# Start-up split of the second memory-KV weight chunk, relocation of one conv output-projection rounding from ScalarE to GpSimd, and reordered FFN block sums

A Trainium2 kernel in raw Bass, reviewed for correctness before it was run.

## The reference

~~~python
import jax, jax.numpy as jnp
from jax import lax
import numpy as np
D_MODEL = 1024
BATCH = 1
SEQ = 512
DEPTH = 2
N_MEM = 256
N_MIXERS = 2
N_GLA = (DEPTH + 1) // 2
N_CONV = DEPTH // 2
GLA_HEADS = 4
GLA_DK = 128
GLA_DV = 256
GLA_QK = GLA_HEADS * GLA_DK
GLA_V = GLA_HEADS * GLA_DV
GLA_GATE_RANK = 16
GLA_GATE_NORM = 16.0
GLA_CHUNK = 64
CONV_CH = D_MODEL
CONV_WIDTH = 31
MEM_HEADS = 4
MEM_DH = 128
MEM_W = MEM_HEADS * MEM_DH
D_FF = 2816
ALPHA = (2 * DEPTH) ** 0.25
BETA = (8 * DEPTH) ** -0.25
LN_EPS = 1e-5
RMS_EPS = 1e-6
GLA_IN = 2 * GLA_QK + 2 * GLA_V + GLA_GATE_RANK + MEM_W
GLA_OUT_IN = GLA_V + MEM_W
CONV_IN = 2 * CONV_CH + MEM_W
CONV_OUT_IN = CONV_CH + MEM_W
kernel_name = "hybrid_gla_conformer_deepnorm_memory"
def layer_norm(x, g, b):
    xf = x.astype(jnp.float32)
    mu = jnp.mean(xf, -1, keepdims=True)
    var = jnp.mean(jnp.square(xf - mu), -1, keepdims=True)
    return ((xf - mu) * lax.rsqrt(var + LN_EPS) * g + b).astype(x.dtype)
def swiglu(x, w_gu, w_down):
    a, b = jnp.split(x @ w_gu, 2, axis=-1)
    return (jax.nn.silu(a) * b) @ w_down
def mem_attention(qm, mem, w_kv):
    B, S, _ = qm.shape
    k, v = jnp.split(mem @ w_kv, 2, axis=-1)
    q = qm.reshape(B, S, MEM_HEADS, MEM_DH)
    k = k.reshape(B, -1, MEM_HEADS, MEM_DH)
    v = v.reshape(B, -1, MEM_HEADS, MEM_DH)
    s = jnp.einsum('bshd,bmhd->bhsm', q, k).astype(jnp.float32) * (MEM_DH ** -0.5)
    p = jax.nn.softmax(s, axis=-1).astype(v.dtype)
    o = jnp.einsum('bhsm,bmhd->bshd', p, v)
    return o.reshape(B, S, MEM_W)
def gla_mix(h, w_gate2, b_gate, g_onorm):
    B, S, _ = h.shape
    N, C = S // GLA_CHUNK, GLA_CHUNK
    splits = [GLA_QK, 2 * GLA_QK, 2 * GLA_QK + GLA_V, 2 * GLA_QK + 2 * GLA_V,
              2 * GLA_QK + 2 * GLA_V + GLA_GATE_RANK]
    q, k, v, r, a, qm = jnp.split(h, splits, axis=-1)
    f32 = jnp.float32
    lg = jax.nn.log_sigmoid((a @ w_gate2 + b_gate).astype(f32)) / GLA_GATE_NORM
    def chunks(t, d):
        return t.astype(f32).reshape(B, N, C, GLA_HEADS, d).transpose(1, 0, 3, 2, 4)
    qc = chunks(q, GLA_DK) * (GLA_DK ** -0.5)
    kc = chunks(k, GLA_DK)
    vc = chunks(v, GLA_DV)
    bcum = jnp.cumsum(chunks(lg, GLA_DK), axis=3)
    b_last = bcum[:, :, :, -1, :]
    qe = qc * jnp.exp(bcum)
    ke = kc * jnp.exp(-bcum)
    kd = kc * jnp.exp(b_last[:, :, :, None, :] - bcum)
    causal = jnp.tril(jnp.ones((C, C), dtype=bool))
    att = jnp.where(causal, jnp.einsum('nbhid,nbhjd->nbhij', qe, ke), 0.0)
    o_intra = jnp.einsum('nbhij,nbhje->nbhie', att, vc)
    def step(state, inp):
        qe_n, kd_n, v_n, bl_n = inp
        o = jnp.einsum('bhcd,bhde->bhce', qe_n, state)
        state = state * jnp.exp(bl_n)[..., None] + jnp.einsum('bhcd,bhce->bhde', kd_n, v_n)
        return state, o
    s0 = jnp.zeros((B, GLA_HEADS, GLA_DK, GLA_DV), f32)
    _, o_inter = lax.scan(step, s0, (qe, kd, vc, b_last))
    o = (o_intra + o_inter).transpose(1, 0, 3, 2, 4).reshape(B, S, GLA_HEADS, GLA_DV)
    o = o * lax.rsqrt(jnp.mean(jnp.square(o), -1, keepdims=True) + RMS_EPS) * g_onorm
    o = o.reshape(B, S, GLA_V) * jax.nn.silu(r.astype(f32))
    return o.astype(h.dtype), qm
def conv_mix(h, w_dw, b_dw, ln_g, ln_b):
    a, gt, qm = jnp.split(h, [CONV_CH, 2 * CONV_CH], axis=-1)
    u = a * jax.nn.sigmoid(gt)
    u = lax.conv_general_dilated(
        u, w_dw[:, None, :], window_strides=(1,), padding=[(CONV_WIDTH - 1, 0)],
        dimension_numbers=('NWC', 'WIO', 'NWC'), feature_group_count=CONV_CH) + b_dw
    u = jax.nn.silu(layer_norm(u, ln_g, ln_b))
    return u, qm
def setup_inputs(seed: int = 0) -> dict:
    key = jax.random.key(seed)
    ks = jax.random.split(key, 20)
    nrm = lambda k, shape, s: jax.random.normal(k, shape, jnp.float32) * s
    return {
        "x": nrm(ks[0], (BATCH, SEQ, D_MODEL), 1.0),
        "mem": nrm(ks[1], (BATCH, N_MEM, D_MODEL), 1.0),
        "ln_g": 1.0 + nrm(ks[2], (DEPTH, 3, D_MODEL), 0.01),
        "ln_b": nrm(ks[3], (DEPTH, 3, D_MODEL), 0.01),
        "ffn1_w_gu": nrm(ks[4], (DEPTH, D_MODEL, 2 * D_FF), D_MODEL ** -0.5),
        "ffn1_w_down": nrm(ks[5], (DEPTH, D_FF, D_MODEL), BETA * D_FF ** -0.5),
        "ffn2_w_gu": nrm(ks[6], (DEPTH, D_MODEL, 2 * D_FF), D_MODEL ** -0.5),
        "ffn2_w_down": nrm(ks[7], (DEPTH, D_FF, D_MODEL), BETA * D_FF ** -0.5),
        "mem_w_kv": nrm(ks[8], (DEPTH, D_MODEL, 2 * MEM_W), D_MODEL ** -0.5),
        "gla_w_in": nrm(ks[9], (N_GLA, D_MODEL, GLA_IN), D_MODEL ** -0.5),
        "gla_w_gate2": nrm(ks[10], (N_GLA, GLA_GATE_RANK, GLA_QK), GLA_GATE_RANK ** -0.5),
        "gla_b_gate": nrm(ks[11], (N_GLA, GLA_QK), 0.01),
        "gla_g_onorm": 1.0 + nrm(ks[12], (N_GLA, GLA_DV), 0.01),
        "gla_w_out": nrm(ks[13], (N_GLA, GLA_OUT_IN, D_MODEL), BETA * GLA_OUT_IN ** -0.5),
        "conv_w_in": nrm(ks[14], (N_CONV, D_MODEL, CONV_IN), D_MODEL ** -0.5),
        "conv_w_dw": nrm(ks[15], (N_CONV, CONV_WIDTH, CONV_CH), CONV_WIDTH ** -0.5),
        "conv_b_dw": nrm(ks[16], (N_CONV, CONV_CH), 0.01),
        "conv_ln_g": 1.0 + nrm(ks[17], (N_CONV, CONV_CH), 0.01),
        "conv_ln_b": nrm(ks[18], (N_CONV, CONV_CH), 0.01),
        "conv_w_out": nrm(ks[19], (N_CONV, CONV_OUT_IN, D_MODEL), BETA * CONV_OUT_IN ** -0.5),
    }
def reference(x, mem, ln_g, ln_b, ffn1_w_gu, ffn1_w_down, ffn2_w_gu, ffn2_w_down, mem_w_kv,
              gla_w_in, gla_w_gate2, gla_b_gate, gla_g_onorm, gla_w_out,
              conv_w_in, conv_w_dw, conv_b_dw, conv_ln_g, conv_ln_b, conv_w_out):
    for i in range(DEPTH):
        j = i // N_MIXERS
        x = layer_norm(ALPHA * x + 0.5 * swiglu(x, ffn1_w_gu[i], ffn1_w_down[i]), ln_g[i, 0], ln_b[i, 0])
        if i % N_MIXERS == 0:
            y, qm = gla_mix(x @ gla_w_in[j], gla_w_gate2[j], gla_b_gate[j], gla_g_onorm[j])
            w_out = gla_w_out[j]
        else:
            y, qm = conv_mix(x @ conv_w_in[j], conv_w_dw[j], conv_b_dw[j], conv_ln_g[j], conv_ln_b[j])
            w_out = conv_w_out[j]
        m = mem_attention(qm, mem, mem_w_kv[i])
        x = layer_norm(ALPHA * x + jnp.concatenate([y, m], axis=-1) @ w_out, ln_g[i, 1], ln_b[i, 1])
        x = layer_norm(ALPHA * x + 0.5 * swiglu(x, ffn2_w_gu[i], ffn2_w_down[i]), ln_g[i, 2], ln_b[i, 2])
    return x
_drawn_inputs = setup_inputs
def setup_inputs(seed=0):
    import zlib
    import numpy as np
    out = dict(_drawn_inputs(seed))
    spreads = {}
    factors = {'gla_w_gate2': 3.108,
     'gla_b_gate': 24.252,
     'gla_g_onorm': 55.629,
     'conv_b_dw': 8.0,
     'conv_ln_g': 53.668,
     'conv_ln_b': 54.165,
     'mem': 3.328,
     'mem_w_kv': 3.24}
    for name, (base, spread) in spreads.items():
        noise = np.random.default_rng([zlib.crc32(name.encode()), seed]).standard_normal(out[name].shape)
        drawn = base * np.exp(spread * noise) if base else spread * noise
        out[name] = __import__('jax').numpy.asarray(drawn.astype(out[name].dtype))
    for name, factor in factors.items():
        out[name] = (out[name] * factor).astype(out[name].dtype)
    return out
~~~

## The kernel before

This version passed the check below.

Parts that the change does not touch are left out, as marked.

~~~python
from contextlib import ExitStack
import concourse.bass as bass
from concourse import mybir
ALU = mybir.AluOpType
ACT = mybir.ActivationFunctionType
F32 = mybir.dt.float32
F32R = mybir.dt.float32r
I32 = mybir.dt.int32
AX_X = mybir.AxisListType.X
P = 128
SEQ = 512
D = 1024
DK = D // P
TB = SEQ // P
NMEM = 256
MB = NMEM // P
FF = 2816
FK = FF // P
HEADS = 4
DKH = 128
CHUNK = 64
NCH = SEQ // CHUNK
RANK = 16
WIDTH = 31
PAD = WIDTH - 1
DEPTH = 2
ALPHA = (2 * DEPTH) ** 0.25
LN_EPS = 1e-5
RMS_EPS = 1e-6
GATE_NORM = 16.0
MEM_SCALE = P ** -0.5
GLA_SCALE = DKH ** -0.5
OUT_K = 12
ALIGN = 112
ROW_G, ROW_B = 0, DEPTH * 3 * DK
ROW_BDW = 2 * ROW_B
ROW_CG, ROW_CB = ROW_BDW + DK, ROW_BDW + 2 * DK
ROW_GATE = ROW_BDW + 3 * DK
ROW_ONORM = ROW_GATE + HEADS
ROWS = ROW_ONORM + 2
KV_N = 0
N_FFN = FK + 16
FFN_N = [8, 70, 108, 168]
GLA_N, GLA_OUT_N = 46, 62
CONV_N, CONV_OUT_N = 146, 160
DIAG_N = CONV_N + 10
N_CHUNKS = 206
DOWN_K = [4, 4, 7, 7]
A_K, B_K = 4, 8
PE_C = 6
EARLY = 9
CONV_BLOCK = [0, 1, 2, 3, None, None, 6, 7, 4, 5]
TAP_BLOCK = [0, 2, 4]
GLU_BLOCK = [0, 1, 2, 3, 6, 7, 4, 5]
GLU_EVAC = [2, 4, 6, 8, 14, 16, 18, 20]
LATE = 3
TAPS_K = [8, 8, 7, 7]
PE_TAPS = sum(TAPS_K)
PLAIN = 2
PER_FFN = 2 * FK - 2 * PLAIN
SUMMED = FK - 2 * PLAIN
KEPT = 6
UP_BANKS = [(2, 3), (6, 7)]
LN_FFN = [0, 2, 3, 6]
LN_GLA_OUT, LN_CONV, LN_CONV_OUT = 1, 4, 5
LN_ROW = {0: 0, 1: 1, 2: 2, 3: 3, 5: 4, 6: 5}
HALVED = [6, 4, 6, 6, DK, 4, 6]
UNIT = [0, 2, 4, 6, 8, 9, 11]
HALF = SEQ // 2
def before(counts):
    return [sum(counts[:i]) for i in range(len(counts))]
Y_BASE = before(HALVED)
ACC_BASE = before([d - 1 for d in HALVED])
HALF_BASE = before([2 * (DK - d) for d in HALVED])
EVEN_BASE = before([6, 8, 6, 6, 0, 8, 6])
DOWN_BANKS = [(0, 1), (6, 7), (2, 3), ((0, 1), (6, 4))]
OUT_BANKS = [(0, 1), (2, 3), ((0, 1, 2, 3), (0, 1, 2, 3))]
FIN_BANK = [7, 6, 4, 7]
ROW_BANK = [(2, 3), (0, 1)]
LAST_ROWS = [(0, 0, 0, 4), (0, 1, 0, 4), (1, 0, 0, 4), (1, 1, 0, 2), (1, 1, 2, 2)]
# ... lines 81 to 91 left out
RES_BASE = [0, 16, 32, 48, 64, 64, 80]
RES_PER = 2
# ... lines 94 to 97 left out
def build(nc, a, out):
    kv_dram = nc.dram_tensor("kv_scratch", (DEPTH, P, 2048), F32, kind="Internal").ap()
    diag_dram = nc.dram_tensor("diag_scratch", (len(TAPS_K), 2, P, 8, 2 * P), F32, kind="Internal").ap()
    lo_dram = nc.dram_tensor("lo_scratch", (EARLY, P, 8, 256), F32, kind="Internal").ap()
    with ExitStack() as ctx:
        def sem(name):
            return ctx.enter_context(nc.semaphore(name))
        def views(*specs):
            got = []
            with ExitStack() as part:
                for n, (name, shape, dt) in enumerate(specs):
                    got.append(part.enter_context(nc.sbuf_tensor(name, shape, dt)))
            return got
        def sb(name, shape, dt=F32):
            return ctx.enter_context(nc.sbuf_tensor(name, shape, dt))
# ... lines 113 to 175 left out
        Z_BANK = [6, 7, 5, 4]
        def r_act(k):
            return qm_g[:, k, :] if k < 4 else r_late[:, k, :]
        R_BANK = [(2, 3), (2, 3), (2, 3), (0, 1)]
# ... lines 180 to 189 left out
        bank = [ctx.enter_context(nc.psum_tensor(f"bank{i}", [P, SEQ], F32)) for i in range(8)]
# ... lines 191 to 194 left out
        T_SUM = [(x11, x12, x11), (x12, x12, x22), (x22, x22, x11), (x21, x21, x22)]
# ... lines 196 to 232 left out
                             "y_ready", "y_hi_done", "y_done", "gla_masks"))
        diag_built, diag_stored = sem("diag_built"), sem("diag_stored")
        diag_loaded = [sem("diag_loaded0"), sem("diag_loaded1")]
        early_loaded, early_hi_done, early_done, early_stored = (
            sem(n) for n in ("early_loaded", "early_hi_done", "early_done", "early_stored"))
        conv_lo_loaded = [sem("conv_lo_loaded0"), sem("conv_lo_loaded1")]
        w_sum, ex_hi_ready, ex_lo_ready, part_mm, part_done, t_sum, t_hi_ready, t_ready = (
            sem(n) for n in ("w_sum", "ex_hi_ready", "ex_lo_ready", "part_mm", "part_done", "t_sum", "t_hi_ready", "t_ready"))
        conv_evac, glu_done, taps_done, conv_pad, tap_split, cin_hi_done, cin_done = (
            sem(n) for n in ("conv_evac", "glu_done", "taps_done", "conv_pad", "tap_split",
                             "cin_hi_done", "cin_done"))
        fin_mm, fin_act, fin_dve, out_stored = (sem(n) for n in ("fin_mm", "fin_act", "fin_dve", "out_stored"))
        gain_loaded, fin_rows, rows_centred = (sem(n) for n in ("gain_loaded", "fin_rows", "rows_centred"))
        block = ctx.enter_context(nc.Block())
        @block.sync
        def _(sp):
            def load(n, s, src, free=None):
                if not isinstance(n, int) or n >= 2:
                    if free is None:
                        sp.wait_ge(lo_ready, n - 1)
                    else:
                        sp.wait_ge(hi_ready, free)
                sp.dma_start(raw[:, s, 0:src.shape[1], 0:src.shape[2]], src).then_inc(raw_loaded[s], 16)
            def cols(w, c0, width=256):
                return w[:, :, bass.ds(c0, width)]
            def ffn(f):
# ... lines 259 to 269 left out
                else:
# ... lines 271 to 279 left out
                    if f < 3:
                        gate_and_up(0)
                        gate_and_up(1)
                        gate_and_up(2)
                        sp.wait_ge(x_ready, x_base((LN_GLA_OUT, LN_FFN[1])[f - 1]) + DK)
                        early_load(0)
                        with sp.Fori(3, FK // 2) as i:
# ... lines 287 to 329 left out
                    src = (src.rearrange("l w (k p) -> (l w k) p", p=P) if len(src.shape) == 3
                           else src.rearrange("l (k p) -> (l k) p", p=P))
                    sp.dma_start(rows_in[r0:r0 + rows, :], src).then_inc(rows_loaded, 16)
                    r0 += rows
                sp.dma_start(dw_in[:, :], a["conv_w_dw"][0]).then_inc(rows_loaded, 16)
            mem = a["mem"][0].rearrange("(b p) d -> p b d", p=P)
            w0 = a["mem_w_kv"][0].rearrange("(k p) n -> p k n", p=P)
            for i in range(2):
                half = slice(4 * i, 4 * i + 4)
                sp.dma_start(mem_in[:, :, i * 512:(i + 1) * 512], mem[:, :, i * 512:(i + 1) * 512]).then_inc(mem_loaded[i], 16)
                sp.dma_start(raw[:, 0, half, :], w0[:, half, 0:256]).then_inc(raw_loaded[0] if i else first_loaded, 16)
            x_rows = a["x"][0].rearrange("(b p) d -> p b d", p=P)
            for n in range(1, 8):
                w = a["mem_w_kv"][n // 4].rearrange("(k p) n -> p k n", p=P)
                load(KV_N + n, n % 2, cols(w, n % 4 * 256))
                if n in (5, 6):
                    i = n - 5
                    sp.dma_start(xin[:, :, i * 512:(i + 1) * 512], x_rows[:, :, i * 512:(i + 1) * 512]).then_inc(x_loaded[i], 16)
            load_parameters()
            ffn(0)
            w = a["gla_w_in"][0].rearrange("(k p) n -> p k n", p=P)
            n = GLA_N
            load(n, 0, cols(w, 3088))
            load(n + 1, 1, cols(w, 3344))
            load(n + 2, 0, cols(w[:, 0:4, :], 3072, RANK))
            load(n + 3, 1, cols(w[:, 4:8, :], 3072, RANK))
            sp.wait_ge(x_ready, x_base(LN_FFN[0]) + DK)
            sp.wait_ge(kv_stored, 64)
            sp.dma_start(kv_of[0], kv_dram[0]).then_inc(kv_loaded, 16)
# ... lines 359 to 366 left out
            def conv_load(j, free=None):
# ... lines 368 to 370 left out
                if free is None:
                    sp.wait_ge(lo_ready, n + j - 1)
                else:
                    sp.wait_ge(hi_ready, free)
                c = CONV_BLOCK[j]
                for g in range(2):
                    sp.dma_start(raw[:, j % 2, :, g * P:(g + 1) * P],
                                 cols(w, g * D + c * P, P)).then_inc(raw_loaded[j % 2], 16)
            for j in range(4):
                conv_load(j)
            sp.wait_ge(x_ready, x_base(LN_FFN[2]) + DK)
            sp.dma_start(kv_of[1], kv_dram[1]).then_inc(kv_loaded, 16)
            sp.wait_ge(early_stored, 16 * (2 * EARLY + 1))
# ... lines 384 to 399 left out
            for name, tiles in (("ln_g", gain), ("ln_b", offset)):
                for j in range(2):
                    row = a[name][DEPTH - 1, 2, 512 * j:512 * j + 512]
                    sp.dma_start(tiles[j], row.partition_broadcast(P)).then_inc(gain_loaded, 16)
            to = out[0].rearrange("(b p) d -> p b d", p=P)
            for k in range(DK):
# ... lines 406 to 413 left out
        def _(pool):
            def split_lo(n, s, kc=8, width=256, after_dve=False):
                pool.wait_ge(hi_ready, n + 1)
                if after_dve:
                    pool.wait_ge(lo_ready, n)
                nc.gpsimd.tensor_tensor(wlo[:, s, 0:kc, 0:width], raw[:, s, 0:kc, 0:width],
                                        whi[:, s, 0:kc, 0:width].bitcast(F32), ALU.subtract).then_inc(lo_ready, 1)
            def spare_lo_parts(ln, n0):
                to = a_spare(ln)
                for i in range(2):
                    pool.wait_ge(hi_ready, n0 + 4 + i + 1)
                    pool.wait_ge(lo_ready, n0 + 4 + i)
                    nc.gpsimd.tensor_tensor(to[:, 1, A_K * i:A_K * i + A_K, :], raw[:, i, 0:A_K, :],
                                            to[:, 0, A_K * i:A_K * i + A_K, :].bitcast(F32), ALU.subtract).then_inc(lo_ready, 1)
            def lo_of(base, ks, tok, lo, hi):
                for k in ks:
                    pool.wait_ge(x_hi_ready, base + k + 1)
                    if base:
                        pool.wait_ge(affine_done, base - DK + k + 1)
# ... lines 433 to 443 left out
            def weight_sums(f, i, s):
                q = summed(f, i, s)
                pool.wait_ge(raw_loaded[s], 16 * (FFN_N[f] // 2 + (3 if f == 3 else 1) + i))
                if not isinstance(q, int) or q >= 2:
                    pool.wait_ge(ex_lo_ready, 2 * q - 2)
                w = raw[:, s, :, :]
                a11, a12, a21, a22 = w[:, 0:4, 0:P], w[:, 4:8, 0:P], w[:, 0:4, P:2 * P], w[:, 4:8, P:2 * P]
                nc.gpsimd.tensor_tensor(s12[s][:, 0], a21, a22, ALU.add).then_inc(w_sum, 1)
                pool.wait_ge(w_sum, 4 * q + 1)
                nc.gpsimd.tensor_tensor(s12[s][:, 1], s12[s][:, 0], a11, ALU.add).then_inc(w_sum, 1)
                nc.gpsimd.tensor_tensor(a21, a21, a11, ALU.add).then_inc(w_sum, 1)
                pool.wait_ge(w_sum, 4 * q + 2)
                if not isinstance(q, int) or q >= 1:
                    pool.wait_ge(ex_lo_ready, 2 * q - 1)
                nc.gpsimd.tensor_tensor(s4, a12, s12[s][:, 1], ALU.add).then_inc(w_sum, 1)
            def all_weight_sums(f):
                pool.wait_ge(t_ready, 4 * f + 4)
                with pool.Fori(PLAIN, FK // 2) as i:
                    weight_sums(f, i, 0)
                    weight_sums(f, i, 1)
            nc.gpsimd.memset(ones[:, :], 1.0).then_inc(consts, 1)
            nc.gpsimd.memset(ident[:, :], 0.0).then_inc(consts, 1)
            pool.wait_ge(consts, 2)
            nc.gpsimd.affine_select(out=ident[:, :], in_=ident[:, :], compare_op=ALU.not_equal, fill=1.0,
                                    base=0, pattern=[[-1, P]], channel_multiplier=1).then_inc(consts, 1)
            nc.gpsimd.memset(minus_half, -0.5).then_inc(consts, 1)
            lo_of(0, range(DK), slice(0, SEQ), xlo, xhi)
            pool.wait_ge(tap_split, 1)
            nc.gpsimd.tensor_tensor(w_tap_lo[:, :], w_dw[:, PE_C * WIDTH:(PE_C + 2) * WIDTH], w_tap_hi[:, :].bitcast(F32),
                                    ALU.subtract).then_inc(tap_split, 1)
            pool.wait_ge(tap_split, 2)
            def diagonal(i):
                g, kc = i // 2, TAPS_K[i // 2]
                if i:
                    pool.wait_ge(diag_stored, 16 * i)
                values = (w_tap_lo if i % 2 else w_tap_hi)[:, :].bitcast(F32).rearrange("p (t j) -> p j t", t=2)
                for t in range(2):
# ... lines 481 to 485 left out
            for i in range(PLAIN):
                diagonal(i)
            pool.wait_ge(t_ready, 4)
            for i in range(PLAIN, FK // 2):
                weight_sums(0, i, 0)
# ... lines 491 to 493 left out
            norm(LN_FFN[0])
            nc.gpsimd.memset(att_mask, 1.0).then_inc(gla_masks, 1)
            pool.wait_ge(gla_masks, 1)
            m = att_mask.rearrange("p (b i) -> p b i", b=TB)
            nc.gpsimd.affine_select(out=m, in_=m, compare_op=ALU.is_ge, fill=0.0, base=0,
                                    pattern=[[0, TB], [1, P]], channel_multiplier=-1).then_inc(gla_masks, 1)
            pool.wait_ge(gla_masks, 2)
            nc.gpsimd.memset(m[0:CHUNK, :, CHUNK:P], 0.0).then_inc(gla_masks, 1)
            for s in range(2):
                pool.wait_ge(hi_ready, GLA_N + 2 + s + 1)
                pool.wait_ge(lo_ready, GLA_N + 2 + s)
                nc.gpsimd.tensor_tensor(whi[:, s, 0:4, RANK:2 * RANK], raw[:, s, 0:4, 0:RANK],
                                        whi[:, s, 0:4, 0:RANK].bitcast(F32), ALU.subtract).then_inc(lo_ready, 1)
            split_lo(GLA_N + 5, 1, after_dve=True)
            with pool.Fori(1, 5) as i:
# ... lines 509 to 511 left out
            split_lo(GLA_N + 15, 1)
            pool.wait_ge(rms_var, 1)
            nc.gpsimd.tensor_tensor(rms_r, rms_v, minus_half, ALU.pow).then_inc(rms_rs, 1)
            split_lo(GLA_OUT_N, 0, A_K)
            split_lo(GLA_OUT_N + 1, 1, A_K)
            split_lo(GLA_OUT_N + 3, 1, B_K, after_dve=True)
            spare_lo_parts(LN_GLA_OUT, GLA_OUT_N)
            split_lo(GLA_OUT_N + 7, 1, B_K, after_dve=True)
            norm(LN_GLA_OUT)
            all_weight_sums(1)
            norm(LN_FFN[1])
            all_weight_sums(2)
            norm(LN_FFN[2])
            nc.gpsimd.memset(conv_in[:, :, 0:PAD], 0.0).then_inc(conv_pad, 1)
            rsqrt(LN_CONV, 0)
            pool.wait_ge(rstd_diag, UNIT[LN_CONV] + 1)
            split_lo(CONV_OUT_N + 2, 0, B_K, after_dve=True)
            pool.wait_ge(hi_ready, CONV_OUT_N + 4)
            pool.wait_ge(w_used, DIAG_N + len(TAPS_K))
            nc.gpsimd.tensor_tensor(b_lo_c[:, :, :], raw[:, 1, :, :], b_hi_c[:, :, :].bitcast(F32), ALU.subtract).then_inc(lo_ready, 1)
            spare_lo_parts(LN_CONV_OUT, CONV_OUT_N)
            split_lo(CONV_OUT_N + 7, 1, B_K, after_dve=True)
            norm(LN_CONV_OUT)
            all_weight_sums(3)
            rsqrt(LN_FFN[3], 0)
            rsqrt(LN_FFN[3], 1)
        @block.scalar
        def _(act):
            def split_hi(turn, s, kc=8, width=256, late=False, used=None):
                n = 2 * turn + s
                if isinstance(n, int) and n >= N_CHUNKS:
# ... lines 543 to 548 left out
                elif isinstance(n, int) and CONV_N <= n < DIAG_N:
                    loads += sum(c is not None for c in CONV_BLOCK[s:n - CONV_N + 1:2])
                act.wait_ge(raw_loaded[s], 16 * loads)
                nc.scalar.copy(whi[:, s, 0:kc, 0:width], raw[:, s, 0:kc, 0:width]).then_inc(hi_ready, 1)
            def extra_hi(f, i, s):
                q = summed(f, i, s)
# ... lines 555 to 565 left out
            def ffn_pair(f, i):
# ... lines 567 to 572 left out
                if by_sums:
                    for n, b in enumerate((0, 3, 2, 1)):
                        tok = slice(n % 2 * HALF, n % 2 * HALF + HALF)
                        nc.scalar.activation(act_out[n // 2][:, tok], bank[b][:, tok], ACT.Silu).then_inc(silu_done, 1)
                else:
                    for t in range(2):
                        nc.scalar.activation(act_out[t], bank[t][:, :], ACT.Silu).then_inc(silu_done, 1)
                if sums_next:
                    extra_hi(f, i + 1, 0)
# ... lines 582 to 655 left out
            def affine(ln, h, ks, hi, g_row, b_row, func=ACT.Identity):
                tok, done = tokens(ln, h), DK * (UNIT[ln] + h)
                def rounded(k):
                    act.wait_ge(affine_done, done + k + 1)
                    nc.scalar.copy(hi[:, k, tok], u[:, k, tok]).then_inc(x_hi_ready, 1)
                for k in ks:
                    act.wait_ge(normed, done + k + 1)
# ... lines 663 to 714 left out
            def probs_back(m, h):
# ... lines 716 to 718 left out
                if g:
                    act.wait_ge(mo_mm, g)
                nc.scalar.copy(probs_t[:, 0, :], bank[6][:, :]).then_inc(pt_evac, 1)
                if m == 1:
                    act.wait_ge(pt_mm, 2 * g + 2)
                    nc.scalar.copy(probs_t[:, 1, :], bank[7][:, :]).then_inc(pt_evac, 1)
            def mo_hi_copy(m, h):
                g = HEADS * m + h
                act.wait_ge(mo_mm, g + 1)
                nc.scalar.copy(mo_hi_of[m][:, h, :], bank[7][:, :]).then_inc(mo_hi_done, 1)
            def x_part(k0):
                for k in range(k0, k0 + 4):
                    act.wait_ge(tr_done, 1 + DK + k)
                    nc.scalar.copy(u[:, k, :], bank[4 + k % 4][:, :]).then_inc(tr_evac, 1)
                    act.wait_ge(tr_evac, 1 + k)
                    nc.scalar.copy(xhi[:, k, :], u[:, k, :]).then_inc(x_hi_ready, 1)
            for k in range(DK):
                act.wait_ge(tr_done, 1 + k)
                nc.scalar.copy(mem_hi[:, k, :], bank[4 + k % 4][:, 0:NMEM]).then_inc(mem_hi_ready, 1)
                if k == 3:
                    act.wait_ge(first_loaded, 16)
                    for i in (0, 2):
                        nc.scalar.copy(whi[:, 0, i:i + 2, :], raw[:, 0, i:i + 2, :]).then_inc(first_hi, 1)
                if k == 5:
                    act.wait_ge(raw_loaded[0], 16)
                    nc.scalar.copy(whi[:, 0, 4:8, :], raw[:, 0, 4:8, :]).then_inc(hi_ready, 1)
            split_hi(0, 1)
            for n in range(8):
                act.wait_ge(w_used, n + 1)
                split_hi(n // 2 + 1, n % 2)
                for t in range(2):
                    c = n % 4
                    to = kv_t[:, n // 4, 2 * c + t, :] if c < 2 else kv_v[:, n // 4, t, (c - 2) * 256:(c - 1) * 256]
                    nc.scalar.copy(to, bank[2 * (n % 2) + t][:, 0:NMEM]).then_inc(kv_evac, 1)
                if n in (4, 5):
                    x_part(4 * (n - 4))
                if n == 6:
                    act.wait_ge(tr_done, 2 * DK + 1)
                    nc.scalar.copy(prm[:, :], bank[4][:, 0:ROWS]).then_inc(tr_evac, 1)
# ... lines 758 to 833 left out
            def r_evac(j):
                act.wait_ge(w_used, GLA_N + 12 + j + 1)
                for t in range(2):
                    nc.scalar.activation(r_act(2 * j + t), bank[R_BANK[j][t]][:, :], ACT.Silu).then_inc(gla_evac, 1)
            kd_evac(0)
            mo_hi_copy(0, 3)
# ... lines 840 to 887 left out
            act.wait_ge(shift_ready, LN_CONV + 1)
            act.wait_ge(x_ready, x_base(LN_FFN[2]) + DK)
            for c in range(4, DK):
                nc.scalar.activation(u[:, c, :], shift, ACT.Identity, scale=-1.0,
# ... lines 892 to 911 left out
            squares(LN_CONV, 1)
            probs_back(1, 2)
            mo_hi_copy(1, 2)
            exps_of(1, 3)
            normalise(1, 3)
            split_hi(CONV_OUT_N // 2, 0, A_K)
            probs_back(1, 3)
            mo_hi_copy(1, 3)
            squares(LN_CONV, 2)
            split_hi(CONV_OUT_N // 2, 1, A_K)
            squares(LN_CONV, 3)
            split_hi(CONV_OUT_N // 2 + 1, 0, B_K)
            act.wait_ge(raw_loaded[1], 16 * (CONV_OUT_N // 2 + 4))
            act.wait_ge(mo_mm, 2 * HEADS)
            nc.scalar.copy(b_hi_c[:, :, :], raw[:, 1, :, :]).then_inc(hi_ready, 1)
            affine(LN_CONV, 0, range(DK), c_hi, ROW_CG, ROW_CB, ACT.Silu)
            out_proj(LN_CONV_OUT, CONV_OUT_N)
            ffn(3)
            ln = LN_FFN[3]
            def last_affine(h, *ks):
                affine(ln, h, ks, None, ROW_G + LN_ROW[ln] * DK, ROW_B + LN_ROW[ln] * DK)
            half_squares(ln, 0, range(6, DK))
            last_affine(0, 0, 1, 2, 3, 4)
            half_squares(ln, 1, range(6, DK))
            last_affine(0, 5, 6, 7)
            for i in range(4):
                act.wait_ge(fin_mm, i + 1)
# ... lines 939 to 941 left out
        def _(dve):
            def split_lo(n, s, kc=8, width=256):
                dve.wait_ge(hi_ready, n + 1)
                if not isinstance(n, int) or n:
                    dve.wait_ge(lo_ready, n)
                nc.vector.tensor_tensor(wlo[:, s, 0:kc, 0:width], raw[:, s, 0:kc, 0:width],
                                        whi[:, s, 0:kc, 0:width].bitcast(F32), ALU.subtract).then_inc(lo_ready, 1)
            def extra_lo(f, i, s):
                q = summed(f, i, s)
                dve.wait_ge(ex_hi_ready, 2 * q + 1)
                nc.vector.tensor_tensor(ex_lo[s][:, 2], s4, ex_hi[s][:, 2].bitcast(F32), ALU.subtract).then_inc(ex_lo_ready, 1)
                dve.wait_ge(ex_hi_ready, 2 * q + 2)
                nc.vector.tensor_tensor(ex_lo[s][:, 0:2], s12[s][:, :, :, :], ex_hi[s][:, 0:2].bitcast(F32),
                                        ALU.subtract).then_inc(ex_lo_ready, 1)
            def x_sums(f):
                base = x_base((None, LN_GLA_OUT, LN_FFN[1], LN_CONV_OUT)[f]) if f else 0
                for j, (to, plus, minus) in enumerate(T_SUM):
                    if f:
                        dve.wait_ge(x_hi_ready, base + (DK if j else DK // 2))
                        dve.wait_ge(x_ready, base + (0, DK // 2, DK, DK)[j])
                    else:
                        dve.wait_ge(x_ready, DK)
                    if j:
                        dve.wait_ge(t_sum, 4 * f + j)
                    nc.vector.tensor_tensor(to, plus, minus, ALU.subtract).then_inc(t_sum, 1)
            def x_sums_lo(f):
                for j, (to, _, _) in enumerate(T_SUM):
                    dve.wait_ge(t_hi_ready, 4 * f + j + 1)
                    nc.vector.tensor_tensor(t_lo[:, j], to, t_hi[:, j].bitcast(F32), ALU.subtract).then_inc(t_ready, 1)
            def h_lo_parts(f, ks):
                for k in ks:
                    dve.wait_ge(h_hi_done, FK * f + k + 1)
                    nc.vector.tensor_tensor(h_lo[:, k, :], hid[:, k, :], h_hi[:, k, :].bitcast(F32), ALU.subtract).then_inc(h_done, 1)
            def plain_pair(f, i):
                if i == 0:
                    x_sums(f)
                else:
                    x_sums_lo(f)
                split_lo(FFN_N[f] + 2 * i + 2, 0)
                if i + 1 == PLAIN:
                    extra_lo(f, i + 1, 0)
                if f + i == 0:
                    dve.wait_ge(kv_stored, 64)
                for t in range(2):
                    dve.wait_ge(w_used, FFN_N[f] + 2 * i + 2)
                    dve.wait_ge(silu_done, gated_by(f, i) + t + 1)
                    nc.vector.tensor_tensor(hid[:, 2 * i + t, :], act_out[t], bank[UP_BANKS[i][t]][:, :], ALU.mult).then_inc(mul_done, 1)
                if i + 1 < PLAIN:
                    split_lo(FFN_N[f] + 2 * i + 3, 1)
            def combine(f, i, g, step):
                q, b = summed(f, i, g), 4 * g
                r1, r5 = bank[b][:, 0:HALF], bank[b + 1][:, HALF:SEQ]
# ... lines 994 to 999 left out
                elif step == 2:
                    dve.wait_ge(part_done, 4 * q + 2)
                    nc.vector.scalar_tensor_tensor(out=r3, in0=r6, scalar=-1.0, in1=p5_copy[:, :], op0=ALU.mult,
                                                   op1=ALU.subtract).then_inc(part_done, 1)
                else:
                    nc.vector.tensor_tensor(r5, r6, p5_copy[:, :], ALU.add).then_inc(part_done, 1)
            def summed_pair(f, i):
# ... lines 1007 to 1012 left out
                if f in (1, 2):
                    dve.wait_ge(early_hi_done, EARLY * (f - 1) - 1 + i)
                    dve.wait_ge(early_stored, 16 * (EARLY * (f - 1) - 1 + i))
                    nc.vector.tensor_tensor(early_lo[:, :, :], early_raw[:, :, :], early_hi[:, :, :].bitcast(F32),
                                            ALU.subtract).then_inc(early_done, 1)
                for step in range(3):
                    combine(f, i, 1, step)
# ... lines 1020 to 1051 left out
            def take_shift(ln):
                dve.wait_ge(y_evac, Y_BASE[ln] + 1)
                dve.wait_ge(shift_ready, ln + 1)
                nc.vector.tensor_tensor(u[:, 0, :], u[:, 0, :], shift, ALU.subtract).then_inc(u0_ready, 1)
            def scaled_x(ln, d):
                res = RES_BASE[ln] + RES_PER * d
# ... lines 1058 to 1060 left out
                else:
                    nc.vector.scalar_tensor_tensor(out=u[:, d, :], in0=src[:, d, :], scalar=ALPHA, in1=shift,
                                                   op0=ALU.mult, op1=ALU.subtract).then_inc(res_done, 1)
                dve.wait_ge(res_done, res + 1)
                nc.vector.scalar_tensor_tensor(out=u[:, d, :], in0=xhi[:, d, :].bitcast(F32), scalar=ALPHA,
# ... lines 1066 to 1273 left out
            def probs_back(m, h):
# ... lines 1275 to 1277 left out
                if g:
                    dve.wait_ge(mo_mm, g)
                nc.vector.tensor_copy(probs_t[:, 1, :], bank[7][:, :]).then_inc(pt_evac, 1)
            def mo_lo_part(m, h):
                dve.wait_ge(mo_hi_done, HEADS * m + h + 1)
                nc.vector.tensor_tensor(mo_lo_of[m][:, h, :], bank[7][:, :], mo_hi_of[m][:, h, :].bitcast(F32),
                                        ALU.subtract).then_inc(mo_done, 1)
            def mem_low(ks):
                for k in ks:
                    dve.wait_ge(mem_hi_ready, k + 1)
                    nc.vector.tensor_tensor(mem_lo[:, k, :], bank[4 + k % 4][:, 0:NMEM], mem_hi[:, k, :].bitcast(F32),
                                            ALU.subtract).then_inc(mem_ready, 1)
            mem_low(range(4))
            for i in (0, 2):
                dve.wait_ge(first_hi, i // 2 + 1)
                nc.vector.tensor_tensor(wlo[:, 0, i:i + 2, :], raw[:, 0, i:i + 2, :], whi[:, 0, i:i + 2, :].bitcast(F32),
                                        ALU.subtract).then_inc(first_lo, 1)
            mem_low(range(4, 6))
            dve.wait_ge(hi_ready, 1)
            nc.vector.tensor_tensor(wlo[:, 0, 4:8, :], raw[:, 0, 4:8, :], whi[:, 0, 4:8, :].bitcast(F32),
                                    ALU.subtract).then_inc(lo_ready, 1)
            mem_low(range(6, 8))
            for n in range(1, 10):
                split_lo(n, n % 2)
            ffn(0)
            dve.wait_ge(x_ready, x_base(LN_FFN[0]) + DK)
            nc.vector.memset(reset, 1.0).then_inc(reset_done, 1)
            dve.wait_ge(reset_done, 1)
            nc.vector.memset(reset[:, 0:SEQ:CHUNK], 0.0).then_inc(gate_chain, 1)
            def gates():
                for h in range(HEADS):
                    dve.wait_ge(z_mm, h + 1)
                    nc.vector.tensor_scalar(bk[:, h, :], bank[Z_BANK[h]][:, :], prm[:, ROW_GATE + h:ROW_GATE + h + 1], None,
                                            ALU.add).then_inc(gate_in, 1)
                for h in range(HEADS):
                    dve.wait_ge(gate_in, h + 1)
                    dve.wait_ge(gate_act, 2 * HEADS + h + 1)
                    nc.vector.scalar_tensor_tensor(out=gate_exp[h], in0=bk[:, h, :], scalar=0.0, in1=gate_exp[h],
                                                   op0=ALU.min, op1=ALU.subtract).then_inc(gate_chain, 1)
                    dve.wait_ge(gate_chain, 2 * h + 2)
                    nc.vector.tensor_tensor_scan(bk[:, h, :], reset, gate_exp[h], 0.0, ALU.mult, ALU.add).then_inc(gate_chain, 1)
                dve.wait_ge(gate_chain, 2 * HEADS + 1)
            def decayed(h):
# ... lines 1321 to 1326 left out
                nc.vector.tensor_tensor(gate_t.rearrange("p (c s) -> p c s", s=CHUNK),
                                        b_h[:, :, CHUNK - 1:CHUNK].to_broadcast([P, NCH, CHUNK]), b_h,
                                        ALU.subtract).then_inc(prods, 1)
                dve.wait_ge(exps, 4 * h + 1)
                nc.vector.scalar_tensor_tensor(out=qkv[:, h, :], in0=qkv[:, h, :], scalar=GLA_SCALE, in1=exp_a,
# ... lines 1332 to 1513 left out
        def _(pe):
# ... lines 1515 to 1789 left out
            def outputs(m, h):
# ... lines 1791 to 1794 left out
                for j in range(MB):
                    last = nc.tensor.matmul(bank[7][:, :], v[:, j, h * P:(h + 1) * P], probs_t[:, j, :],
                                            start=(j == 0), stop=(j == MB - 1))
                last.then_inc(mo_mm, 1)
            def keep_busy(count):
                for _ in range(count):
# ... lines 1801 to 1823 left out
                    last.then_inc(tr_done, 1)
            def parameters():
                pe.wait_ge(rows_loaded, 16 * 8)
                pe.wait_ge(tr_evac, 5)
                nc.tensor.transpose(bank[4][:, 0:ROWS], rows_in[:, :], ident[0:ROWS, 0:ROWS]).then_inc(tr_done, 1)
                pe.wait_ge(tr_evac, 6)
                for k in range(DK):
                    last = nc.tensor.transpose(bank[5][:, k * WIDTH:(k + 1) * WIDTH], dw_in[:, k * P:(k + 1) * P],
                                               ident[0:WIDTH, 0:WIDTH])
                last.then_inc(tr_done, 1)
            keep_busy(2)
            for n in range(8):
                if n:
                    pe.wait_ge(lo_ready, n + 1)
                if n >= 2:
                    pe.wait_ge(kv_evac, 2 * (n - 1))
                if n % 4 < 2:
                    for k in range(DK):
                        if n == 0:
                            pe.wait_ge(mem_ready, k + 1)
                            if k < 4 and k % 2 == 0:
                                pe.wait_ge(first_lo, k // 2 + 1)
                            elif k == 4:
                                pe.wait_ge(lo_ready, 1)
                        for t in range(2):
                            last = mm3(bank[2 * (n % 2) + t][:, 0:NMEM], n % 2, k, t, mem_hi[:, k, :], mem_lo[:, k, :], k == 0, k == DK - 1)
                else:
                    for j in range(MB):
                        to, rows = bank[2 * (n % 2) + j][:, 0:256], slice(j * P, (j + 1) * P)
                        for k in range(DK):
                            nc.tensor.matmul(to, mem_hi[:, k, rows], whi[:, n % 2, k, :], start=(k == 0), stop=False)
                            nc.tensor.matmul(to, mem_hi[:, k, rows], wlo[:, n % 2, k, :], start=False, stop=False)
                            last = nc.tensor.matmul(to, mem_lo[:, k, rows], whi[:, n % 2, k, :], start=False, stop=(k == DK - 1))
                last.then_inc(w_used, 1)
                if n in (4, 5):
                    x_part(4 * (n - 4))
                if n == 6:
# ... lines 1861 to 1874 left out
            def values(j):
                pe.wait_ge(lo_ready, n0 + 4 + j + 1)
                for b in range(TB):
                    to = bank[2 * (j % 2) + b // 2][:, (b % 2) * 256:(b % 2) * 256 + 256]
# ... lines 1879 to 1885 left out
            def gates_of_r(first, count):
                for i in range(first, first + count):
                    j, k = divmod(i, DK)
                    if k == 0:
                        pe.wait_ge(lo_ready, n0 + 12 + j + 1)
                        if j < 3:
                            pe.wait_ge(gla_evac, 21 + 2 * j)
# ... lines 1893 to 1898 left out
            def low_rank():
                for s in range(2):
                    pe.wait_ge(lo_ready, n0 + 2 + s + 1)
                    for k in range(4):
                        both = (whi[:, s, k, 0:2 * RANK], xhi[:, 4 * s + k, :], bank[4][0:2 * RANK, :])
# ... lines 1904 to 2100 left out
_INS = ["x", "mem", "ln_g", "ln_b", "ffn1_w_gu", "ffn1_w_down", "ffn2_w_gu", "ffn2_w_down", "mem_w_kv",
        "gla_w_in", "gla_w_gate2", "gla_b_gate", "gla_g_onorm", "gla_w_out",
        "conv_w_in", "conv_w_dw", "conv_b_dw", "conv_ln_g", "conv_ln_b", "conv_w_out"]
def kernel(**inputs):
# ... lines 2105 to 2110 left out
    for name in _INS:
        x = _np.ascontiguousarray(inputs[name])
        arrays[f"in_{name}_dram"] = x
        aps[name] = nc.dram_tensor(f"in_{name}_dram", x.shape, _mybir.dt.from_np(x.dtype), kind="ExternalInput").ap()
    out = nc.dram_tensor("out_0_dram", (1, SEQ, D), _mybir.dt.float32, kind="ExternalOutput").ap()
# ... lines 2116 to 2119 left out
~~~

## The change

The change shortens three critical paths. The second memory key/value weight chunk is loaded, rounded and split in two halves, so TensorE can start on its first four K-blocks before the rest arrives. The high part of one conv output-projection chunk moves from ScalarE to GpSimd, and ScalarE uses the freed time to preload the Silu table before the conv layer-norm affine. In each FFN only two of the four block differences now come before the weight split that TensorE needs next, and the other two follow it.

~~~diff
--- before.py
+++ after.py
@@ -241,9 +241,11 @@
         conv_evac, glu_done, taps_done, conv_pad, tap_split, cin_hi_done, cin_done = (
             sem(n) for n in ("conv_evac", "glu_done", "taps_done", "conv_pad", "tap_split",
                              "cin_hi_done", "cin_done"))
         fin_mm, fin_act, fin_dve, out_stored = (sem(n) for n in ("fin_mm", "fin_act", "fin_dve", "out_stored"))
-        gain_loaded, fin_rows, rows_centred = (sem(n) for n in ("gain_loaded", "fin_rows", "rows_centred"))
+        gain_loaded, fin_rows, rows_centred, b_hi_done = (
+            sem(n) for n in ("gain_loaded", "fin_rows", "rows_centred", "b_hi_done"))
+        second_loaded, second_hi, second_lo = (sem(n) for n in ("second_loaded", "second_hi", "second_lo"))
         block = ctx.enter_context(nc.Block())
         @block.sync
         def _(sp):
             def load(n, s, src, free=None):
@@ -338,9 +340,11 @@
                 half = slice(4 * i, 4 * i + 4)
                 sp.dma_start(mem_in[:, :, i * 512:(i + 1) * 512], mem[:, :, i * 512:(i + 1) * 512]).then_inc(mem_loaded[i], 16)
                 sp.dma_start(raw[:, 0, half, :], w0[:, half, 0:256]).then_inc(raw_loaded[0] if i else first_loaded, 16)
             x_rows = a["x"][0].rearrange("(b p) d -> p b d", p=P)
-            for n in range(1, 8):
+            sp.dma_start(raw[:, 1, 0:4, :], w0[:, 0:4, 256:512]).then_inc(second_loaded, 16)
+            sp.dma_start(raw[:, 1, 4:8, :], w0[:, 4:8, 256:512]).then_inc(raw_loaded[1], 16)
+            for n in range(2, 8):
                 w = a["mem_w_kv"][n // 4].rearrange("(k p) n -> p k n", p=P)
                 load(KV_N + n, n % 2, cols(w, n % 4 * 256))
                 if n in (5, 6):
                     i = n - 5
@@ -525,9 +529,12 @@
             nc.gpsimd.memset(conv_in[:, :, 0:PAD], 0.0).then_inc(conv_pad, 1)
             rsqrt(LN_CONV, 0)
             pool.wait_ge(rstd_diag, UNIT[LN_CONV] + 1)
             split_lo(CONV_OUT_N + 2, 0, B_K, after_dve=True)
-            pool.wait_ge(hi_ready, CONV_OUT_N + 4)
+            pool.wait_ge(raw_loaded[1], 16 * (CONV_OUT_N // 2 + 4))
+            pool.wait_ge(mo_mm, 2 * HEADS)
+            nc.gpsimd.tensor_copy(b_hi_c[:, :, :], raw[:, 1, :, :]).then_inc(b_hi_done, 1)
+            pool.wait_ge(b_hi_done, 1)
             pool.wait_ge(w_used, DIAG_N + len(TAPS_K))
             nc.gpsimd.tensor_tensor(b_lo_c[:, :, :], raw[:, 1, :, :], b_hi_c[:, :, :].bitcast(F32), ALU.subtract).then_inc(lo_ready, 1)
             spare_lo_parts(LN_CONV_OUT, CONV_OUT_N)
             split_lo(CONV_OUT_N + 7, 1, B_K, after_dve=True)
@@ -741,9 +748,12 @@
                         nc.scalar.copy(whi[:, 0, i:i + 2, :], raw[:, 0, i:i + 2, :]).then_inc(first_hi, 1)
                 if k == 5:
                     act.wait_ge(raw_loaded[0], 16)
                     nc.scalar.copy(whi[:, 0, 4:8, :], raw[:, 0, 4:8, :]).then_inc(hi_ready, 1)
-            split_hi(0, 1)
+            act.wait_ge(second_loaded, 16)
+            nc.scalar.copy(whi[:, 1, 0:4, :], raw[:, 1, 0:4, :]).then_inc(second_hi, 1)
+            act.wait_ge(raw_loaded[1], 16)
+            nc.scalar.copy(whi[:, 1, 4:8, :], raw[:, 1, 4:8, :]).then_inc(hi_ready, 1)
             for n in range(8):
                 act.wait_ge(w_used, n + 1)
                 split_hi(n // 2 + 1, n % 2)
                 for t in range(2):
@@ -920,11 +930,10 @@
             squares(LN_CONV, 2)
             split_hi(CONV_OUT_N // 2, 1, A_K)
             squares(LN_CONV, 3)
             split_hi(CONV_OUT_N // 2 + 1, 0, B_K)
-            act.wait_ge(raw_loaded[1], 16 * (CONV_OUT_N // 2 + 4))
-            act.wait_ge(mo_mm, 2 * HEADS)
-            nc.scalar.copy(b_hi_c[:, :, :], raw[:, 1, :, :]).then_inc(hi_ready, 1)
+            act.sem_inc(hi_ready, 1)
+            nc.scalar.activation(tiny[:, 68:69], ones[:, 0:1], ACT.Silu)
             affine(LN_CONV, 0, range(DK), c_hi, ROW_CG, ROW_CB, ACT.Silu)
             out_proj(LN_CONV_OUT, CONV_OUT_N)
             ffn(3)
             ln = LN_FFN[3]
@@ -952,16 +961,13 @@
                 nc.vector.tensor_tensor(ex_lo[s][:, 2], s4, ex_hi[s][:, 2].bitcast(F32), ALU.subtract).then_inc(ex_lo_ready, 1)
                 dve.wait_ge(ex_hi_ready, 2 * q + 2)
                 nc.vector.tensor_tensor(ex_lo[s][:, 0:2], s12[s][:, :, :, :], ex_hi[s][:, 0:2].bitcast(F32),
                                         ALU.subtract).then_inc(ex_lo_ready, 1)
-            def x_sums(f):
+            def x_sums(f, js):
                 base = x_base((None, LN_GLA_OUT, LN_FFN[1], LN_CONV_OUT)[f]) if f else 0
-                for j, (to, plus, minus) in enumerate(T_SUM):
-                    if f:
-                        dve.wait_ge(x_hi_ready, base + (DK if j else DK // 2))
-                        dve.wait_ge(x_ready, base + (0, DK // 2, DK, DK)[j])
-                    else:
-                        dve.wait_ge(x_ready, DK)
+                dve.wait_ge(x_ready, base + DK)
+                for j in js:
+                    to, plus, minus = T_SUM[j]
                     if j:
                         dve.wait_ge(t_sum, 4 * f + j)
                     nc.vector.tensor_tensor(to, plus, minus, ALU.subtract).then_inc(t_sum, 1)
             def x_sums_lo(f):
@@ -973,12 +979,14 @@
                     dve.wait_ge(h_hi_done, FK * f + k + 1)
                     nc.vector.tensor_tensor(h_lo[:, k, :], hid[:, k, :], h_hi[:, k, :].bitcast(F32), ALU.subtract).then_inc(h_done, 1)
             def plain_pair(f, i):
                 if i == 0:
-                    x_sums(f)
+                    x_sums(f, (0, 1))
                 else:
                     x_sums_lo(f)
                 split_lo(FFN_N[f] + 2 * i + 2, 0)
+                if i == 0:
+                    x_sums(f, (2, 3))
                 if i + 1 == PLAIN:
                     extra_lo(f, i + 1, 0)
                 if f + i == 0:
                     dve.wait_ge(kv_stored, 64)
@@ -1296,9 +1304,15 @@
             dve.wait_ge(hi_ready, 1)
             nc.vector.tensor_tensor(wlo[:, 0, 4:8, :], raw[:, 0, 4:8, :], whi[:, 0, 4:8, :].bitcast(F32),
                                     ALU.subtract).then_inc(lo_ready, 1)
             mem_low(range(6, 8))
-            for n in range(1, 10):
+            dve.wait_ge(second_hi, 1)
+            nc.vector.tensor_tensor(wlo[:, 1, 0:4, :], raw[:, 1, 0:4, :], whi[:, 1, 0:4, :].bitcast(F32),
+                                    ALU.subtract).then_inc(second_lo, 1)
+            dve.wait_ge(hi_ready, 2)
+            nc.vector.tensor_tensor(wlo[:, 1, 4:8, :], raw[:, 1, 4:8, :], whi[:, 1, 4:8, :].bitcast(F32),
+                                    ALU.subtract).then_inc(lo_ready, 1)
+            for n in range(2, 10):
                 split_lo(n, n % 2)
             ffn(0)
             dve.wait_ge(x_ready, x_base(LN_FFN[0]) + DK)
             nc.vector.memset(reset, 1.0).then_inc(reset_done, 1)
@@ -1832,11 +1846,10 @@
                                                ident[0:WIDTH, 0:WIDTH])
                 last.then_inc(tr_done, 1)
             keep_busy(2)
             for n in range(8):
-                if n:
+                if n >= 2:
                     pe.wait_ge(lo_ready, n + 1)
-                if n >= 2:
                     pe.wait_ge(kv_evac, 2 * (n - 1))
                 if n % 4 < 2:
                     for k in range(DK):
                         if n == 0:
@@ -1844,8 +1857,12 @@
                             if k < 4 and k % 2 == 0:
                                 pe.wait_ge(first_lo, k // 2 + 1)
                             elif k == 4:
                                 pe.wait_ge(lo_ready, 1)
+                        elif n == 1 and k == 0:
+                            pe.wait_ge(second_lo, 1)
+                        elif n == 1 and k == 4:
+                            pe.wait_ge(lo_ready, 2)
                         for t in range(2):
                             last = mm3(bank[2 * (n % 2) + t][:, 0:NMEM], n % 2, k, t, mem_hi[:, k, :], mem_lo[:, k, :], k == 0, k == DK - 1)
                 else:
                     for j in range(MB):
~~~

## The check

The check is the build for the chip, then a run in the instruction-level simulator with its race detector on. The run must end, and the outputs must be finite and agree with the reference within bounds. The ways it can end:

A. it passes
B. a data race: two accesses to the same memory (SBUF, PSUM or DRAM) that nothing orders, a PSUM bank conflict among them
C. a semaphore race: a wait that different increments can meet, or an increment or clear that is not ordered with a wait and can change what the wait sees
D. deadlock or hang: instructions wait on each other for ever, whether the build finds the cycle, the simulator stops, or the run times out
E. NaN or inf turns up in an output or on the way
F. wrong values: finite, but they differ from the reference by more than the check allows
G. a read of memory that was never written or still holds another tile's data, or an access out of bounds
H. the build refuses the kernel: no space, an operand or instruction that the hardware rules do not allow, or a check of the builder such as low-precision accumulation
I. the chip stops the program with an error

## The review, before the run

**`hi_ready` around the conv output projection (least trusted).** Chunk 162 is rounded by `split_hi(CONV_OUT_N // 2 + 1, 0, B_K)`, whose copy takes `hi_ready` to 163. Next comes `act.sem_inc(hi_ready, 1)`, which takes it to 164 with no data behind it. The total is unchanged, so waits for 165 and above keep their meaning.

The doubt is order. GpSimd's `split_lo(CONV_OUT_N + 2, 0, B_K, after_dve=True)` waits for 163. If the bare increment could land while the 2048-element copy is in flight, 162 + 1 would release that wait early. The Trainium skill's PSUM page says a sequencer-only increment does not signal completion of earlier engine work. No wait separates the two here. This is safe only if the simulator and detector keep one engine's increments in program order. Chunks 156–159 also appear in the `hi_ready` numbering but not in `raw_loaded`, so data-free increments probably already exist in omitted lines.

**`b_hi_c` on GpSimd.**
- The copy waits for `raw_loaded[1]` at 16·84. Slot 1 has 82 odd chunks through 163, plus 4 doubled conv loads, minus 2 diagonal chunks, which gives 84.
- It also waits for `mo_mm` 8, the old guard on that memory.
- ScalarE's former program order is replaced by GpSimd's earlier wait for 163, which follows `squares(LN_CONV, 3)` and `mo_hi_copy(1, 3)`.
- The subtraction waits for `b_hi_done` 1, so the read after write is covered. It still waits for `w_used` 160 before writing `b_lo_c`.
- An ordinary reload of slot 1 with chunk 165 waits for `lo_ready` 164, after both GpSimd reads.
- GpSimd already writes float32r through `split_lo`, so the output type is not new.

**ScalarE without its old waits.** `mo_hi_copy(1, 3)` already waits for `mo_mm` 8, so `affine(LN_CONV, ...)` loses no attention ordering. `affine` still waits for `normed`. The dummy Silu writes `tiny[:, 68:69]`, whose declaration is not shown. It reads `ones`, which was set at the start and is ordered by many later handshakes.

**Second KV chunk.**
- `second_loaded` and `raw_loaded[1]` each receive 16, so `raw_loaded[1]` keeps its old count.
- ScalarE waits for each half. Its increments are `second_hi` 1 and `hi_ready` 2.
- VectorE waits for those, then gives `second_lo` 1 and `lo_ready` 2.
- TensorE waits for `second_lo` at k = 0 and `lo_ready` 2 at k = 4. `mem_ready` 8 was consumed during n = 0.
- `load(3)` waits for `lo_ready` 2, which follows both VectorE reads and, through `second_hi` and `hi_ready`, both ScalarE reads.
- The loops now begin at n = 2, so nothing is issued twice. Banks 2 and 3 keep their old assignment.

**`x_sums`.** The sums overwrite the x blocks in place. The new wait, `dve.wait_ge(x_ready, base + DK)`, is at least as strong as each old `x_ready` wait. The low parts shown in `lo_of` wait for `x_hi_ready`, so the rounding reads are also finished. The chain `t_sum` 4f+j remains for j = 1, 2 and 3.

Moving j = 2, 3 behind `split_lo(FFN_N[f] + 2 * i + 2, 0)` would deadlock if ScalarE rounded all four sums before producing `hi_ready` FFN_N+3. That part of `ffn_pair` is hidden. VectorE consumes the rounded sums only in pair 1, through `x_sums_lo`, so ScalarE rounding them after that split is the natural order.

**Other checks.** Shapes of the halves match: four K-blocks by 256 columns. The arithmetic is unchanged apart from the engine of one rounding. Four semaphores are added, and no SBUF is added.

The bare increment is the main remaining risk. Its numbering is right, and engine-order treatment by the simulator is the likelier case.

Chances: A 0.61, B 0.08, C 0.13, D 0.06, E 0.01, F 0.04, G 0.02, H 0.04, I 0.01.

Forecast: A

## The result

The version failed with a semaphore race.

~~~text
SemaphoreRace: Pool (I-1254) waits for semaphore $110 hi_ready >= 163, which can be met by Activation (I-2912) (incremented it to 163) and also by Activation (I-2913) (incremented it to 164): on hardware the wait may pass after either.
~~~

## The repair

A later version passed the same check. Against the failing version:

~~~diff
--- before.py
+++ after.py
@@ -925,21 +925,22 @@
             exps_of(1, 3)
             normalise(1, 3)
             split_hi(CONV_OUT_N // 2, 0, A_K)
             probs_back(1, 3)
             mo_hi_copy(1, 3)
             squares(LN_CONV, 2)
             split_hi(CONV_OUT_N // 2, 1, A_K)
             squares(LN_CONV, 3)
             split_hi(CONV_OUT_N // 2 + 1, 0, B_K)
-            act.sem_inc(hi_ready, 1)
             nc.scalar.activation(tiny[:, 68:69], ones[:, 0:1], ACT.Silu)
             affine(LN_CONV, 0, range(DK), c_hi, ROW_CG, ROW_CB, ACT.Silu)
+            act.wait_ge(b_hi_done, 1)
+            act.sem_inc(hi_ready, 1)
             out_proj(LN_CONV_OUT, CONV_OUT_N)
             ffn(3)
             ln = LN_FFN[3]
             def last_affine(h, *ks):
                 affine(ln, h, ks, None, ROW_G + LN_ROW[ln] * DK, ROW_B + LN_ROW[ln] * DK)
             half_squares(ln, 0, range(6, DK))
             last_affine(0, 0, 1, 2, 3, 4)
             half_squares(ln, 1, range(6, DK))
             last_affine(0, 5, 6, 7)
~~~

## Why

**The fault.** Two adjacent ScalarE lines raise `hi_ready`, and nothing orders them against each other as completions:

`split_hi(CONV_OUT_N // 2 + 1, 0, B_K)`
`act.sem_inc(hi_ready, 1)`

The first has turn 160 // 2 + 1 = 81 and s = 0, so n = 2 · 81 + 0 = 162. Its `nc.scalar.copy(whi...)` takes `hi_ready` from 162 to 163 when it completes. The second is a bare increment with no data behind it and no wait between it and the copy. Normally it takes the count to 164.

GpSimd calls `split_lo(CONV_OUT_N + 2, 0, B_K, after_dve=True)`, which runs `pool.wait_ge(hi_ready, n + 1)`, a wait for 163. It then subtracts `whi[:, s, ...]` from `raw[:, s, ...]`.

A bare increment is sequencer work. The Trainium skill's PSUM page says that such an instruction waits only for earlier ones to be dispatched, not to complete. The increment can therefore arrive while the copy is running: 162 + 1 = 163 comes from the wrong source, and the copy makes it 164 afterwards. The tool's two Activation instructions, I-2912 to 163 and I-2913 to 164, fit this copy and this `sem_inc`.

In the version before, the second increment hung on another ScalarE copy, the one into `b_hi_c`. Nothing in the lines shown makes its two waits (`raw_loaded[1]` and `mo_mm`) follow GpSimd's wait for 163, yet that version passed. The likely reason is that two copies in ScalarE's FIFO queue complete in order. Moving the copy to GpSimd while keeping the count with `sem_inc` removed that order.

**The repair.** It deletes the early `sem_inc` and adds these lines after the affine call:

`act.wait_ge(b_hi_done, 1)`
`act.sem_inc(hi_ready, 1)`

`b_hi_done` is raised by GpSimd's `tensor_copy` into `b_hi_c`. In GpSimd's program that copy stands after the `split_lo` that waits for 163. So 164 cannot be produced until GpSimd has passed that wait, and only the ScalarE copy can satisfy it.

This is a cure, not a silenced check. It also restores the meaning of 164, which again says that `b_hi_c` has been written. The increment stays ahead of `out_proj`, so the waits for 165 and 166 in `spare_lo_parts` keep their numbers.

The wait does the ordering. Placing it after the affine lets ScalarE do that work before it waits for GpSimd. No cycle arises in the lines shown: neither GpSimd's copy nor the waits listed before it require the LN_CONV affine.

The other parts of the change (the second KV chunk, the `x_sums` reorder, the dummy Silu and `b_hi_done` itself) stay as they were in the version that passed.

**Not settled.** Whether moving the `sem_inc` without the new wait would pass is not run; the affine contains waits whose producers lie partly in lines left out. The message names only the wait for 163, and other waits on this count may lie in those lines too.

## On a chip

It could do harm: GpSimd could subtract a half-written `whi[:, 0]` from `raw[:, 0]`, giving a wrong low part for chunk 162 and finite wrong values in the conv output projection, with no error raised. This rests on the PSUM page's rule that sequencer increments do not signal completion, together with the code; no chip run is shown.

## The review in hindsight

The review found the exact place, put it first and worked out the right arithmetic: "If the bare increment could land while the 2048-element copy is in flight, 162 + 1 would release that wait early." It also cited the rule that decides the matter and noted that "No wait separates the two here." It then gave C 0.13 and forecast A.

The step that went wrong was "engine-order treatment by the simulator is the likelier case". That assumed a leniency which no line or page supported, against the very rule just cited. The supporting remark, that "data-free increments probably already exist in omitted lines", was a guess. Even if true, it would not have covered this increment, because each one has to be ordered after the waits for lower counts on its own semaphore, or after the completion of the instructions whose increments those waits count.

The closing test needed only shown code. It was enough to look for a wait on ScalarE, between the copy and `sem_inc`, for something that happens after the copy completes or after GpSimd passes 163. There is none. "The total is unchanged" protects later waits but says nothing about the wait one count lower.

## What to carry to other kernels

When work moves to another engine and a bare semaphore increment is left behind to preserve the numbering, treat that increment as a new, unordered producer. Check the waits just below its value as well as those at or above it, because it can arrive before the preceding engine instruction completes and supply that instruction's count. Check that a wait in front of it orders it after the preceding instruction's completion or after every earlier waiter. A semaphore raised by the moved work can serve here because that work stands behind the earlier waiter in its engine's program; check that this holds. Keeping the total right does not keep the order right.
